# A change to a kernel

A Trainium2 kernel in Tile. Each change is traced through the code before it is run; then its result is given, and at the end why.

## The inputs

From the reference program:

~~~python
D_MODEL = 1024
BATCH = 1
SEQ = 512
DEPTH = 1
D_CONV = D_MODEL // 2
CONV_WIDTH = 31
GROUP_DIM = 64
N_HEADS = 8
N_KV_HEADS = 2
HEAD_DIM = 64
D_ATTN = N_HEADS * HEAD_DIM
D_KV = N_KV_HEADS * HEAD_DIM
WINDOW = 128
BLOCK = 128
D_IN = 2 * D_CONV + D_ATTN + 2 * D_KV
N_GROUPS = 4
EXPERTS_PER_GROUP = 8
N_EXPERTS = N_GROUPS * EXPERTS_PER_GROUP
TOP_K = 2
D_EXPERT = D_MODEL // 4
ALPHA = (2.0 * DEPTH) ** 0.25
BETA = (8.0 * DEPTH) ** -0.25
EPS = 1e-5
NEG_INF = -1e30
kernel_name = "hymba_conformer_swa_sink_hmoe_deepnorm_adaln"
_drawn_inputs = setup_inputs
def setup_inputs(seed: int = 0) -> dict:
    key = jax.random.key(seed)
    ks = jax.random.split(key, 32)
    L, D = DEPTH, D_MODEL
    nrm = lambda k, shp, s: jax.random.normal(k, shp, jnp.float32) * s
    col_scale = jnp.concatenate([
        jnp.full((2 * D_CONV,), BETA), jnp.ones((D_ATTN + D_KV,)), jnp.full((D_KV,), BETA)])
    return {
        "x": nrm(ks[0], (BATCH, SEQ, D), 1.0),
        "c": nrm(ks[1], (BATCH, D), 1.0),
        "w_ada": nrm(ks[2], (L, D, 6 * D), 0.5 * D ** -0.5),
        "b_ada": nrm(ks[3], (L, 6 * D), 0.02),
        "w_in": nrm(ks[4], (L, D, D_IN), D ** -0.5) * col_scale,
        "b_in": nrm(ks[5], (L, D_IN), 0.02),
        "conv_w": nrm(ks[6], (L, CONV_WIDTH, D_CONV), CONV_WIDTH ** -0.5),
        "conv_b": nrm(ks[7], (L, D_CONV), 0.02),
        "conv_ln_g": 1.0 + nrm(ks[8], (L, D_CONV), 0.02),
        "conv_ln_b": nrm(ks[9], (L, D_CONV), 0.02),
        "conv_out_g": 1.0 + nrm(ks[10], (L, D_CONV), 0.02),
        "sinks": nrm(ks[11], (L, N_HEADS), 0.5),
        "attn_out_g": 1.0 + nrm(ks[12], (L, D_ATTN), 0.02),
        "w_out": nrm(ks[13], (L, D_CONV + D_ATTN, D), (D_CONV + D_ATTN) ** -0.5 * BETA),
        "b_out": nrm(ks[14], (L, D), 0.02),
        "ln1_g": 1.0 + nrm(ks[15], (L, D), 0.02),
        "ln1_b": nrm(ks[16], (L, D), 0.02),
        "w_router_group": nrm(ks[17], (L, D, N_GROUPS), D ** -0.5),
        "b_router_group": nrm(ks[18], (L, N_GROUPS), 0.01),
        "w_router_expert": nrm(ks[19], (L, D, N_EXPERTS), D ** -0.5),
        "b_router_expert": nrm(ks[20], (L, N_EXPERTS), 0.01),
        "w_gate": nrm(ks[21], (L, N_EXPERTS, D, D_EXPERT), D ** -0.5 * BETA),
        "w_up": nrm(ks[22], (L, N_EXPERTS, D, D_EXPERT), D ** -0.5 * BETA),
        "w_down": nrm(ks[23], (L, N_EXPERTS, D_EXPERT, D), D_EXPERT ** -0.5 * BETA),
        "ln2_g": 1.0 + nrm(ks[24], (L, D), 0.02),
        "ln2_b": nrm(ks[25], (L, D), 0.02),
    }
def setup_inputs(seed=0):
    import zlib
    import numpy as np
    out = dict(_drawn_inputs(seed))
    spreads = {}
    factors = {'b_ada': 4.806,
     'b_in': 5.545,
     'conv_b': 7.882,
     'conv_ln_g': 8.0,
     'conv_ln_b': 8.0,
     'conv_out_g': 8.0,
     'sinks': 8.0,
     'attn_out_g': 8.0,
     'b_out': 8.0,
     'ln1_g': 2.848,
     'ln1_b': 2.85,
     'w_router_group': 4.556,
     'b_router_group': 8.0,
     'w_router_expert': 4.519,
     'b_router_expert': 8.0,
     'w_gate': 4.15,
     'w_up': 3.991,
     'w_down': 4.012,
     'ln2_g': 2.859,
     'ln2_b': 2.806}
    for name, (base, spread) in spreads.items():
        noise = np.random.default_rng([zlib.crc32(name.encode()), seed]).standard_normal(out[name].shape)
        drawn = base * np.exp(spread * noise) if base else spread * noise
        out[name] = __import__('jax').numpy.asarray(drawn.astype(out[name].dtype))
    for name, factor in factors.items():
        out[name] = (out[name] * factor).astype(out[name].dtype)
    return out
~~~

## The kernel

This version passes the check below. Parts that the changes do not touch are left out, as marked.

~~~python
from contextlib import ExitStack
import concourse.bass as bass
import concourse.tile as tile
from concourse import mybir
from concourse.masks import make_identity
from concourse._compat import with_exitstack
F32 = mybir.dt.float32
F32R = mybir.dt.float32r
BF = mybir.dt.bfloat16
F16 = mybir.dt.float16
I32 = mybir.dt.int32
U32 = mybir.dt.uint32
AF = mybir.ActivationFunctionType
ALU = mybir.AluOpType
ET = mybir.EngineType
AX = mybir.AxisListType
P = 128
SEQ = 512
D = 1024
NB = 4
KD = 8
NE = 32
FE = 256
DC = 512
TAPS = 31
ALPHA = 2.0 ** 0.25
EPS = 1e-5
BIGN = -1e30
NOSLOT = 4096.0
@with_exitstack
def hymba_block(ctx, tc, x, c, w_ada, b_ada, w_in, b_in, conv_w, conv_b, conv_ln_g, conv_ln_b,
                conv_out_g, sinks, attn_out_g, w_out, b_out, ln1_g, ln1_b, w_rg, b_rg, w_re, b_re,
                w_gate, w_up, w_down, ln2_g, ln2_b, out, dbg=None):
# ... lines 34 to 38 left out
    def pool(name, bufs=1, **kw):
        return ctx.enter_context(tc.tile_pool(name=name, bufs=bufs, **kw))
    cst = pool("cst")
# ... lines 42 to 44 left out
    ps1 = ExitStack()
# ... lines 46 to 50 left out
    pc1 = p1.enter_context(tc.tile_pool(name="cst1", bufs=1, side="right"))
    inp = ExitStack()
    pi = inp.enter_context(tc.tile_pool(name="inp", bufs=1, side="right"))
    def psA(name):
        return ps.tile([P, 512], F32, tag="A", name=name, bufs=4)
    def psB(name):
        return ps.tile([P, 512], F32, tag="B", name=name, bufs=2)
    def pstp(name):
        return ps.tile([P, 512], F32, tag="tp", name=name, bufs=2)
    def w4(name, dt=F32):
        return pr.tile([P, D], dt, tag="w4", name=name, bufs=4)
    def k2(name, dt=F32):
        return ph.tile([P, 512], dt, tag="k2", name=name, bufs=3)
    def bcast(ap, n):
        return bass.AP(tensor=ap.tensor, offset=ap.offset, ap=[[0, n]] + [list(a) for a in ap.ap])
    V, S, G = nc.vector, nc.scalar, nc.gpsimd
    class InOrder:
        def matmul(self, *a, **kw):
            return tc.keep_in_program_order(nc.tensor.matmul(*a, **kw))
        def transpose(self, *a, **kw):
            return tc.keep_in_program_order(nc.tensor.transpose(*a, **kw))
    T = InOrder()
# ... lines 73 to 93 left out
    xacc = cst.tile([P, NB, D], F32, name="xacc")
# ... lines 95 to 115 left out
    for key, src in (("bq", b_in[0, 1024:1536]), ("ag", attn_out_g[0])):
# ... lines 117 to 140 left out
    def load_ada0(i, h):
        def go(t):
            src = w_ada[4 * h * P:4 * (h + 1) * P, 0:2048].rearrange("(kk p) (v q n) -> p kk v q n", kk=4, v=2, q=4)
# ... lines 144 to 149 left out
    def load_in(c0, c1=None):
# ... lines 151 to 160 left out
    def load_quarter(i):
        cs = slice(i * 256, (i + 1) * 256)
# ... lines 163 to 177 left out
    ident = cst.tile([P, P], F32, name="ident")
# ... lines 179 to 192 left out
    onesb = pc1.tile([P, P], BF, name="onesb")
    V.memset(onesb, 1.0)
    triu = pc1.tile([P, P], BF, name="triu")
    G.affine_select(out=triu, in_=onesb, pattern=[[1, P]], compare_op=ALU.is_gt, fill=0.0,
                    base=0, channel_multiplier=-1)
    maskf = k2("maskf")[:, 0:256]
    V.memset(maskf, 0.0)
    G.affine_select(out=maskf[:, 0:128], in_=maskf[:, 0:128], pattern=[[1, P]],
                    compare_op=ALU.is_gt, fill=BIGN, base=0, channel_multiplier=-1)
    G.affine_select(out=maskf[:, 128:256], in_=maskf[:, 128:256], pattern=[[-1, P]],
                    compare_op=ALU.is_ge, fill=BIGN, base=0, channel_multiplier=1)
    maskb = pc1.tile([P, 256], BF, name="maskb")
    G.tensor_copy(maskb, maskf)
    iota1 = cst.tile([P, 800], F16, name="iota1")
    G.iota(iota1, pattern=[[1, 800]], base=0, channel_multiplier=0, allow_small_or_imprecise_dtypes=True)
    iota0 = pc1.tile([P, 32], F32, name="iota0")
    G.iota(iota0, pattern=[[1, 32]], base=0, channel_multiplier=0, allow_small_or_imprecise_dtypes=True)
# ... lines 210 to 216 left out
    tp = pstp("tp_stc")
# ... lines 218 to 227 left out
    col = pc1.tile([P, 64], F32, name="col")
# ... lines 229 to 232 left out
    def columns():
        tp = pstp("tp_stg")
        T.transpose(tp[:, 0:64], stg, ident[0:64, 0:64])
        V.tensor_copy(col, tp[:, 0:64])
        tp = pstp("tp_cw")
# ... lines 238 to 241 left out
    def x_t(k):
        tp = pstp("tp_x")
# ... lines 244 to 246 left out
    def ada0(acc, i, h):
        t = ck["a0", i, h].rearrange("p (kk n) -> p kk n", kk=4)
        for j in range(4):
            T.matmul(acc[j * 32:(j + 1) * 32, :], crep[:, 4 * h + j, :], t[:, j, :], start=h == 0, stop=h == 1,
                     tile_position=(0, j * 32))
# ... lines 252 to 254 left out
    def finish0(acc, i):
# ... lines 256 to 260 left out
        ks = slice(2 * i, 2 * i + 2)
# ... lines 262 to 277 left out
    units = []
# ... lines 279 to 286 left out
    def split(u, a):
# ... lines 288 to 291 left out
        for i, src in enumerate(srcs):
            cs = slice(i * w, (i + 1) * w)
# ... lines 294 to 299 left out
    def split4(u, i):
        src = units[u][1]()[0][:, 2 * i:2 * i + 2, :]
# ... lines 302 to 342 left out
    held = {}
    def post_ua(g, acc):
        held[g] = acc
    def post_ub(g, acc):
        sg = pm_.tile([P, 512], F32, tag="sg", name="sg", bufs=2)
        S.activation(sg, acc, AF.Sigmoid, bias=C("bu", 4 + g))
# ... lines 349 to 358 left out
        S.activation(kT, acc, AF.Identity, bias=C("bkv", 0))
    def post_v(acc):
        vT = pm_.tile([P, 512], F32, tag="sg", name="vT", bufs=2)
        S.activation(vT, acc, AF.Identity, bias=C("bkv", 1))
        held["v"] = vT
        RW.done()
    def v_t():
        tp = pstp("tp_v")
# ... lines 367 to 464 left out
    T = nc.tensor
# ... lines 466 to 481 left out
    pr0 = rws.enter_context(tc.tile_pool(name="rows0", bufs=1, side="right", reuse_waits="tile"))
    row = {}
    att = ExitStack()
    pa_ = att.enter_context(tc.tile_pool(name="att", bufs=1, reuse_waits="tile"))
# ... lines 486 to 500 left out
    def rstd(pm, nm, rt=None, bias=epst):
# ... lines 502 to 504 left out
        S.activation(rt, rt, AF.Exp, scale=-0.5)
# ... lines 506 to 512 left out
    def scores(b, h):
        k0, ks = keys(b)
# ... lines 515 to 524 left out
    def maxima(b, h):
# ... lines 526 to 529 left out
        nm, es, rs = st_[b, "s"]
        hs = slice(4 * h, 4 * h + 4)
# ... lines 532 to 536 left out
    def exponentials(b, h):
        k0 = keys(b)[0]
        nm, es, rs = st_[b, "s"]
# ... lines 540 to 545 left out
    def denominators(b):
        nm, es, rs = st_[b, "s"]
        V.tensor_add(rs, rs, es)
        V.scalar_tensor_tensor(rs, rs, EPS, rs, op0=ALU.mult, op1=ALU.mult)
    def weights_t(b):
        k0 = keys(b)[0]
        ex = st_[b, "ex"]
        for kt in range(k0, 2):
            for s in range(2):
                tp = pstp("tp_p")
# ... lines 556 to 627 left out
    Yd = dram.tile([2 * SEQ, D], F32, name="Yd")
# ... lines 629 to 656 left out
    for i, src in enumerate((flat[1, 1024:2048], ln1_b[0])):
# ... lines 658 to 665 left out
    V.tensor_scalar(sc2, sc2, 1.0, None, op0=ALU.add)
# ... lines 667 to 701 left out
    row["lg"] = pr0.tile([P, D], F32, tag="rw", name="rlg")
    nc.sync.dma_start(row["lg"], bcast(ln1_g[0], P))
    S.activation(row["lg"], row["lg"], AF.Copy, scale=ALPHA)
    wo = [ck["wo", i // 2][:, (i % 2) * D:(i % 2 + 1) * D].rearrange("p (c k) -> p c k", k=KD) for i in range(KD)]
    pr = rws.enter_context(tc.tile_pool(name="rows", bufs=1, side="right", reuse_waits="tile"))
    slots = [grp[0], grp[1]]
    W = {}
    loads = [(q, i) for q in range(8) for i in range(6)]
    nld = [0]
    def load_group(t, q, i, eng=None):
        eng = eng or nc.sync
        if i < 4:
            t = t.rearrange("p (j m k f) -> p j m (k f)", j=4, m=2, k=2)
            for m, w in enumerate((w_gate, w_up)):
# ... lines 716 to 723 left out
    def emit_loads(upto):
        while nld[0] < min(upto, len(loads)):
            q, i = loads[nld[0]]
            W[q, i] = load_group(slots[nld[0] % NG], q, i)
            nld[0] += 1
    emit_loads(2)
    xhd = dram.tile([SEQ, D], F32, name="xhd")
    Aall = pc1.tile([P, NB, 32], BF, name="Aall")
    def small(nm, n, dt=F32):
        return pr.tile([P, n], dt, tag=f"s_{nm}{n}", name=nm, bufs=2 if nm in ("mv", "ve", "nmr", "st", "dd") else 1)
    sx = {}
    def oproj(b, hf, mids={}):
        if hf == 0:
            sx[b, "st"] = small("st", 12)
            sx[b, "xh"] = pr.tile([P, D], F32, name=f"xh{b}")
        po = psA("po")
        for i, k in enumerate([4, 5, 6, 7, 0, 1, 2, 3]):
# ... lines 741 to 744 left out
        xv = sx[b, "xh"].rearrange("t (k p) -> t p k", p=P)[:, :, 4 * hf:4 * hf + 4]
        tv = xacc[:, b, :].rearrange("t (p k) -> t p k", k=KD)[:, :, 4 * hf:4 * hf + 4]
        V.tensor_tensor(xv, po.rearrange("t (c k) -> t c k", k=4), tv, op=ALU.add)
        V.bn_stats(sx[b, "st"][:, hf * 6:(hf + 1) * 6], sx[b, "xh"][:, hf * 512:(hf + 1) * 512])
    def moments(b):
# ... lines 750 to 752 left out
        V.tensor_scalar(ve, mv[:, 1:2], EPS / ALPHA ** 2, None, op0=ALU.add)
        rst = small(f"rst{b}", 1)
        G.tensor_tensor(rst, ve, mhalf, op=ALU.pow)
        nmr = small("nmr", 1)
        V.scalar_tensor_tensor(nmr, mv[:, 0:1], -1.0, rst, op0=ALU.mult, op1=ALU.mult)
        lgb = small(f"lgb{b}", 40)
        V.scalar_tensor_tensor(lgb, csb, nmr, brb, op0=ALU.mult, op1=ALU.add)
        sx[b, "n"] = rst, nmr, lgb
    def normal(b):
        xh = sx[b, "xh"]
        S.activation(xh, xh, AF.Identity, bias=sx[b, "n"][1], scale=sx[b, "n"][0])
        nc.sync.dma_start(xhd[b * P:(b + 1) * P, :], xh)
    def residual1(b):
        tv = xacc[:, b, :].rearrange("t (p k) -> t p k", k=KD)
        G.tensor_tensor(tv, sx[b, "xh"].rearrange("t (k p) -> t p k", p=P),
                        row["lg"].rearrange("t (p k) -> t p k", k=KD), op=ALU.mult)
    def transposed(b, hf):
        xh = sx[b, "xh"]
        if hf == 0:
            sx[b, "xhT"] = pr.tile([P, KD, P], F32, tag="xhT", name="xhT")
        tp = pstp("tp_h")
        for q in range(4):
            T.transpose(tp[:, q * P:(q + 1) * P], xh[:, (4 * hf + q) * P:(4 * hf + q + 1) * P], ident)
        S.copy(sx[b, "xhT"][:, 4 * hf:4 * hf + 4, :].rearrange("p k t -> p (k t)"), tp)
    def logits(b, ks=range(KD)):
        for k in ks:
            T.matmul(pls[:, b, :], sx[b, "xhT"][:, k, :], wr[:, k, :], start=k == 0, stop=k == KD - 1)
    rt_ = {}
    def choose(bs):
# ... lines 782 to 784 left out
        for i, b in enumerate(bs):
            V.scalar_tensor_tensor(lg[:, i, :], pls[:, b, :], sx[b, "n"][0], sx[b, "n"][2], op0=ALU.mult, op1=ALU.add)
# ... lines 787 to 795 left out
        V.tensor_tensor(om, iota0[:, None, 0:4].to_broadcast([P, n, 4]), gf[:, :, None].to_broadcast([P, n, 4]),
                        op=ALU.not_equal)
        em = small("em", 32 * n).rearrange("p (b c) -> p b c", b=n)
        for i in range(n):
            V.scalar_tensor_tensor(em[:, i, :].rearrange("p (g e) -> p g e", g=4),
                                   om[:, i, :, None].to_broadcast([P, 4, 8]), BIGN,
                                   lg[:, i, 8:40].rearrange("p (g e) -> p g e", g=4), op0=ALU.mult, op1=ALU.add)
# ... lines 803 to 811 left out
        V.tensor_tensor(E, iota0[:, None, :].to_broadcast([P, 2 * n, 32]), ef[:, :, None].to_broadcast([P, 2 * n, 32]),
                        op=ALU.is_equal)
        Ev = E.rearrange("p (b k) e -> p b k e", k=2)
        V.tensor_add(Aall[:, b0:b0 + n, :], Ev[:, :, 0, :], Ev[:, :, 1, :])
        dd = small("dd", 6 * n).rearrange("p (b c) -> p b c", b=n)
        V.tensor_sub(dd[:, :, 0:4], lg[:, :, 0:4], g8[:, :, 0:1].to_broadcast([P, n, 4]))
        V.tensor_sub(dd[:, :, 4:6], e8[:, :, 0:2], e8[:, :, 0:1].to_broadcast([P, n, 2]))
        rt_[b0] = dd
    def exps(b):
        S.activation(rt_[b], rt_[b], AF.Exp)
    def rank(bs):
        for b in bs:
            T.matmul(prk[:, b, :], triu, Aall[:, b, :], start=True, stop=b == 0, skip_group_check=True)
            for bb in range(b):
                T.matmul(prk[:, b, :], onesb, Aall[:, bb, :], start=False, stop=bb == b - 1, skip_group_check=True)
    def first_slots(bs):
# ... lines 828 to 832 left out
        rt = k2("rt")[:, 0:64 * n].rearrange("p (b k e) -> p b k e", b=n, k=2)
        V.tensor_mul(rt, Ev, prk[:, b0:b0 + n, None, :].to_broadcast([P, n, 2, 32]))
        V.tensor_reduce(rk, rt.rearrange("p b k e -> p (b k) e"), axis=AX.X, op=ALU.add)
        R = R32[:, 2 * b0:2 * (b0 + n), :]
        V.tensor_tensor(R, iota0[:, None, :].to_broadcast([P, 2 * n, 32]), rk[:, :, None].to_broadcast([P, 2 * n, 32]),
                        op=ALU.is_equal)
        Lt = Ltok[:, 2 * b0:2 * (b0 + n), :]
        V.tensor_tensor(Lt, E, s4[:, b0:b0 + n, :, 0].rearrange("p b k -> p (b k)")[:, :, None]
                        .to_broadcast([P, 2 * n, 32]), op=ALU.mult)
    def slots0(bs):
        for b in bs:
            for k in range(2):
                c = 2 * b + k
                for j in range(4):
                    T.matmul(psl[j * 32:(j + 1) * 32, 0:8], R32[:, c, :], Ltok[:, c, 8 * j:8 * j + 8],
                             start=c == 0, stop=c == 7, tile_position=(0, j * 32), skip_group_check=True)
    def gates(bs):
# ... lines 850 to 853 left out
        V.tensor_reduce(gs, dd[:, :, 0:4], axis=AX.X, op=ALU.add)
        es = small("es", n)
        V.tensor_reduce(es, dd[:, :, 4:6], axis=AX.X, op=ALU.add)
# ... lines 857 to 859 left out
        V.tensor_mul(w2, dd[:, :, 4:6], es[:, :, None].to_broadcast([P, n, 2]))
        V.tensor_copy(s4[:, b0:b0 + n, :, 1].bitcast(F32R), w2)
        V.tensor_sub(s4[:, b0:b0 + n, :, 2], w2, s4[:, b0:b0 + n, :, 1])
    def tables(b):
        L = pr.tile([P, 2, 32], F32, tag="L", name="L", bufs=2)
        V.tensor_tensor(L, Eall[:, 2 * b:2 * b + 2, :], s4[:, b, :, 3:4].to_broadcast([P, 2, 32]), op=ALU.mult)
        def products():
            for k in range(2):
                c = 2 * b + k
                for j in range(4):
                    T.matmul(psl[j * 32:(j + 1) * 32, 8:16], R32[:, c, :], L[:, k, 8 * j:8 * j + 8],
                             start=False, stop=c == 7, tile_position=(0, j * 32), skip_group_check=True)
        return products
    def first_rows(bs):
        n = len(bs)
        cs = slice(2 * bs[0], 2 * (bs[0] + n))
# ... lines 876 to 878 left out
        o2 = k2("o2")[:, 0:256 * n].rearrange("p (c j r) -> p c j r", j=4, r=32)
        V.tensor_tensor(o2, Eall[:, cs, :].rearrange("p c (j q) -> p c j q", q=8)[:, :, :, 0:1].to_broadcast([P, 2 * n, 4, 32]),
                        R32[:, cs, None, :].to_broadcast([P, 2 * n, 4, 32]), op=ALU.mult)
        ov = o2.rearrange("p (b k) j r -> p b k (j r)", k=2)
        V.tensor_add(OH[:, bs[0]:bs[0] + n, :], ov[:, :, 0, :], ov[:, :, 1, :])
    def gather0(b, ks=range(KD)):
        for k in ks:
            T.matmul(xg0[k // 4][:, (k % 4) * P:(k % 4 + 1) * P], sx[b, "xh"][:, k * P:(k + 1) * P], OH[:, b, :],
                     start=b == 0 and k % 4 == 0, stop=b == NB - 1, skip_group_check=True)
    rtt = pc1.tile([P, D], F32, tag="bm", name="rtt")
    OH = rtt[:, 0:512].rearrange("p (b s) -> p b s", b=NB)
# ... lines 890 to 892 left out
    rkall = pr.tile([P, 2 * NB], F32, name="rkall")
    oproj(0, 0)
    att_out(2)
    psm = psB("psm")
    prk = psm[:, 0:128].rearrange("p (b e) -> p b e", b=NB)
    pcn = psm[:, 128:160]
    pls = psm[:, 192:352].rearrange("p (b c) -> p b c", b=NB)
# ... lines 900 to 907 left out
    def tabs(b):
        if b >= 0:
            slots0([b])
            done[b]()
    for b in range(1, NB):
        if b > 1:
            gates([b - 2])
            done[b - 2] = tables(b - 2)
        oproj(b, 0, {3: lambda: (transposed(b - 1, 1), weights_t(3) if b == 1 else None),
                     6: lambda: (logits(b - 1), normal(b - 1), residual1(b - 1))})
        if b == 1:
            values(3)
        choose([b - 1])
        exps(b - 1)
        oproj(b, 1, {1: lambda: tabs(b - 2), 4: lambda: transposed(b, 0), 6: lambda: (
            rank([b - 1]), first_slots([b - 1]), first_rows([b - 1]), logits(b, range(4)) if b == NB - 1 else None)})
        if b == 1:
            att_rms(3)
            att_out(3)
            att.close()
            mid.close()
            ringB = pool("ringB", reuse_waits="tile")
            slots += [ringB.tile([P, 4096], F32, name=f"grpB{i}") for i in range(NGB)]
            emit_loads(len(slots))
            psl = psA("psl")[:, 0:32]
        moments(b)
    xg0 = [psA("xg0"), psA("xg1")]
    gather0(0, range(4))
    transposed(3, 1)
    gather0(0, range(4, KD))
    logits(3, range(4, KD))
    normal(3)
    choose([3])
    gather0(1)
    gather0(2, range(4))
    rank([3])
    gather0(2, range(4, KD))
    exps(3)
    S.preload_act_table_set("silu_and_others")
    first_slots([3])
    first_rows([3])
    gates([2])
    gather0(3)
    xt0 = cst.tile([P, KD, P], F32, name="xt0")
    for k in range(KD):
        src = xg0[k // 4][:, (k % 4) * P:(k % 4 + 1) * P]
        if k < 4:
            V.tensor_scalar(xt0[:, k, :], src, Gc[:, k:k + 1], Bc[:, k:k + 1], op0=ALU.mult, op1=ALU.add)
        else:
            S.activation(xt0[:, k, :], src, AF.Identity, bias=Bc[:, k:k + 1], scale=Gc[:, k:k + 1])
# ... lines 958 to 968 stand in the diff
        V.scalar_tensor_tensor(kf, pcn, lim, kf, op0=ALU.is_gt, op1=ALU.add)
    X = cst.tile([P, 5, 8], F32, name="X")
# ... lines 971 to 1066 stand in the diff
    slots += [ringC.tile([P, 4096], F32, name=f"grpC{i}") for i in range(NGC)]
# ... lines 1068 to 1077 stand in the diff
                             bounds_check=SEQ - 1, oob_is_err=False)
# ... lines 1079 to 1104 stand in the diff
                k = 4 * hf + q
                if q % 2:
                    S.activation(xt[:, k, :], tp[:, q * P:(q + 1) * P], AF.Identity, bias=Bc[:, k:k + 1],
                                 scale=Gc[:, k:k + 1])
                else:
# ... lines 1110 to 1161 stand in the diff
        with tc.If(value(56, ENG + [ET.SP], NU) > 2):
            for q in range(8):
                n = value(q, ENG + [ET.SP], NU)
                for g in range(2, NU):
# ... lines 1166 to 1221 stand in the diff
    def residual(b, n):
# ... lines 1223 to 1251 stand in the diff
        return fsm[:, nfs[0] - n:nfs[0]]
    def f_add(b, n):
# ... lines 1254 to 1272 stand in the diff
        mv = f_small(2)
        V.bn_aggr(mv, st)
# ... lines 1275 to 1285 stand in the diff
            V.scalar_tensor_tensor(t[:, fs], pcs[b][n], mv[:, 0:1], ln2r[:, 0, fs], op0=ALU.subtract, op1=ALU.mult)
        if b < NB - 1:
# ... lines 1288 to 1293 stand in the diff
                V.scalar_tensor_tensor(t[:, fs], t[:, fs], rst, ln2r[:, 1, fs], op0=ALU.mult, op1=ALU.add)
                nc.sync.dma_start(out[b * P:(b + 1) * P, fs], t[:, fs])
TCK = dict(schedule_with_timeline_sim=True)
NPT = 12
VF = (4,) * 8 + (4, 3) * 5 + (0, 0)
PF = (2, 3) * 8 + (2, 2, 2, 2)
WARM = (512, 256, 512)
UB = 3
UM = 0
NGB = 3
# ... lines 1304 to 1310 stand in the diff
_OUTS = [((1, 512, 1024), 'float32')]
def kernel(**inputs):
    import numpy as _np
    import concourse.bacc as _bacc
    from concourse.bass_utils import run_bass_kernel_spmd as _run
    nc = _bacc.Bacc("TRN2", target_bir_lowering=False, num_devices=1)
    arrays, args = {}, []
    for name in _INS:
        a = _np.ascontiguousarray(inputs[name])
        arrays[f"in_{name}_dram"] = a
        args.append(nc.dram_tensor(f"in_{name}_dram", a.shape, mybir.dt.from_np(a.dtype), kind="ExternalInput").ap())
    for i, (shape, dtype) in enumerate(_OUTS):
        dt = mybir.dt.from_np(_np.dtype(dtype))
        args.append(nc.dram_tensor(f"out_{i}_dram", shape, dt, kind="ExternalOutput").ap())
    with tile.TileContext(nc, **TCK) as tc:
        hymba_block(tc, *args)
    r = _run(nc, [arrays], core_ids=[0])
    return r.results[0]["out_0_dram"]
~~~

## The check

Each version is built for the chip and then run in the instruction-level simulator with its race detector on. The run must end, and the outputs must be finite and agree with the reference within bounds. A version can fail by a data race, a semaphore race, a deadlock, NaN or inf, wrong values, a read of memory that it has not written, or a refusal by the build. The simulator fills memory that was never written with NaN and refuses most reads of bytes that still belong to an earlier tile. Tile gives a tile its slot at its first write; tiles of one tag take their slots in the order in which the code first writes them, while other ready work may be reordered; a deadlock over slots is found when the kernel is built.

## Change 1, to the kernel above

~~~diff
--- before.py
+++ after.py
@@ -958,11 +958,39 @@
     slots += grp[2:]
     emit_loads(len(slots))
     residual1(3)
-    for b in range(NB):
-        T.matmul(pcn, onesb, Aall[:, b, :], start=b == 0, stop=b == NB - 1, skip_group_check=True)
     done[2] = tables(2)
     gates([3])
     done[3] = tables(3)
+    gu0 = psA("gu0")
+    def gate_up0(ks):
+        for k in ks:
+            for j in range(4):
+                T.matmul(gu0[j * 32:(j + 1) * 32, :], xt0[:, k, j * 32:(j + 1) * 32], W[0, k // 2][:, j, :, k % 2, :],
+                         start=k == 0, stop=k == KD - 1, tile_position=(0, j * 32))
+    gate_up0(range(2))
+    tabs(2)
+    tabs(3)
+    for b in range(NB):
+        T.matmul(pcn, onesb, Aall[:, b, :], start=b == 0, stop=b == NB - 1, skip_group_check=True)
+    gate_up0(range(2, KD))
+    NS = 72
+    tk = cst.tile([P, NS], F32, name="tk")
+    gt = cst.tile([P, NS], F32, name="gt")
+    idg = cst.tile([P, NS], I32, name="idg")
+    ids = cst.tile([P, NS], I32, name="ids")
+    ixf = cst.tile([P, NS], F32, name="ixf")
+    def index(c0, c1):
+        cs = slice(c0, c1)
+        n = c1 - c0
+        ix = ixf[:, 0:n]
+        V.tensor_scalar(ix, tk[:, cs], 0.0, NOSLOT, op0=ALU.is_equal, op1=ALU.mult)
+        V.scalar_tensor_tensor(ix, tk[:, cs], -1.0, ix, op0=ALU.add, op1=ALU.add)
+        V.tensor_copy(ids[:, cs], ix)
+        V.tensor_scalar(tk[:, cs], ix, SEQ - 0.5, -float(SEQ), op0=ALU.is_gt, op1=ALU.mult)
+        V.tensor_add(tk[:, cs], tk[:, cs], ix)
+        V.tensor_copy(idg[:, cs], tk[:, cs])
+    V.tensor_copy(tk[:, 0:8], psl[:, 0:8])
+    index(0, 8)
     kf = cst.tile([P, 32], F32, name="kf")
     V.tensor_scalar(kf, pcn, 32.5, None, op0=ALU.is_gt)
     for lim in (160.5, 288.5, 416.5):
@@ -971,96 +999,17 @@
     V.memset(X[:, 0, :], 0.0)
     for j in range(4):
         V.tensor_add(X[:, j + 1, :], X[:, j, :], kf[:, 8 * j:8 * j + 8])
-    cnt = cst.tile([P, 57], I32, name="cnt")
-    lf = cst.tile([P, 57], F32, name="lf")
-    V.tensor_copy(lf[:, 0:8], X[:, 4, :])
-    V.tensor_reduce(lf[:, 56:57], X[:, 4, :], axis=AX.X, op=ALU.max)
-    for g in range(NU):
-        lg_ = lf[:, 8 + 8 * g:16 + 8 * g]
-        V.tensor_scalar(lg_, X[:, 1, :], g + 0.5, None, op0=ALU.is_lt)
-        for j in (2, 3):
-            V.scalar_tensor_tensor(lg_, X[:, j, :], g + 0.5, lg_, op0=ALU.is_lt, op1=ALU.add)
-    V.tensor_copy(cnt, lf)
     xe_ = k2("xe")[:, 0:256].rearrange("p (c e) -> p c e", c=8)
     V.tensor_mul(xe_, Eall, X[:, 0:4, :].rearrange("p j q -> p (j q)")[:, None, :].to_broadcast([P, 8, 32]))
-    rq = pr.tile([P, 8], F32, name="rq")
+    rq = cst.tile([P, 8], F32, name="rq")
     V.tensor_reduce(rq, xe_, axis=AX.X, op=ALU.add)
     V.scalar_tensor_tensor(rq, rkall, 31.5, rq, op0=ALU.is_gt, op1=ALU.mult)
     V.scalar_tensor_tensor(rq, rq, 128.0, rkall, op0=ALU.mult, op1=ALU.add)
-    Eq = pr.tile([P, 8, 8], F32, name="Eq")
+    Eq = k2("Eq")[:, 0:64].rearrange("p (c q) -> p c q", c=8)
     V.tensor_reduce(Eq, Eall.rearrange("p c (j q) -> p c q j", j=4), axis=AX.X, op=ALU.add)
-    Lq = pr.tile([P, 8, 4, 8], F32R, name="Lq")
+    Lq = cst.tile([P, 8, 4, 8], F32R, name="Lq")
     V.tensor_tensor(Lq, Eq[:, :, None, :].to_broadcast([P, 8, 4, 8]),
                     s4.rearrange("p b k a -> p (b k) a")[:, :, :, None].to_broadcast([P, 8, 4, 8]), op=ALU.mult)
-    ptab = psB("ptab")
-    def unit_table(c):
-        R, R2 = k2("R", F32R), k2("R2", F32R)[:, 0:256]
-        V.tensor_scalar(R, iota1[:, 32:544], rq[:, c:c + 1], None, op0=ALU.is_equal)
-        V.tensor_scalar(R2, iota1[:, 544:800], rq[:, c:c + 1], None, op0=ALU.is_equal)
-        L = Lq[:, c].rearrange("p a q -> p (a q)")
-        T.matmul(ptab[0:32, :], L, R, start=c == 0, stop=c == 7, skip_group_check=True)
-        T.matmul(ptab[32:64, 0:256], L.bitcast(F32), R2.bitcast(F32), start=c == 0, stop=c == 7, tile_position=(0, 32),
-                 skip_group_check=True)
-    gu0 = psA("gu0")
-    def gate_up0(ks):
-        for k in ks:
-            for j in range(4):
-                T.matmul(gu0[j * 32:(j + 1) * 32, :], xt0[:, k, j * 32:(j + 1) * 32], W[0, k // 2][:, j, :, k % 2, :],
-                         start=k == 0, stop=k == KD - 1, tile_position=(0, j * 32))
-    ENG = [ET.PE, ET.Activation, ET.DVE, ET.Pool]
-    def value(c, engines, most):
-        return nc.values_load(cnt[0:1, c:c + 1], min_val=0, max_val=most, engines=engines,
-                              skip_runtime_bounds_check_because="counts of 512 tokens")
-    gate_up0(range(2))
-    tabs(2)
-    tabs(3)
-    gate_up0(range(2, 4))
-    NS = 72
-    tk = cst.tile([P, NS], F32, name="tk")
-    gt = cst.tile([P, NS], F32, name="gt")
-    idg = cst.tile([P, NS], I32, name="idg")
-    ids = cst.tile([P, NS], I32, name="ids")
-    ixf = k2("ixf")[:, 0:2 * NS].rearrange("p (i s) -> p i s", i=2)
-    def index(c0, c1):
-        cs = slice(c0, c1)
-        V.tensor_scalar(ixf[:, 0, cs], tk[:, cs], 0.0, NOSLOT, op0=ALU.is_equal, op1=ALU.mult)
-        V.scalar_tensor_tensor(ixf[:, 0, cs], tk[:, cs], -1.0, ixf[:, 0, cs], op0=ALU.add, op1=ALU.add)
-        V.tensor_copy(ids[:, cs], ixf[:, 0, cs])
-        V.tensor_scalar(ixf[:, 1, cs], tk[:, cs], SEQ + 0.5, -float(SEQ), op0=ALU.is_gt, op1=ALU.mult)
-        V.tensor_add(tk[:, cs], tk[:, cs], ixf[:, 1, cs])
-        V.tensor_add(ixf[:, 0, cs], ixf[:, 0, cs], ixf[:, 1, cs])
-        V.tensor_copy(idg[:, cs], ixf[:, 0, cs])
-    V.tensor_copy(tk[:, 0:8], psl[:, 0:8])
-    V.tensor_copy(gt[:, 0:8], psl[:, 8:16])
-    index(0, 8)
-    gate_up0(range(4, 6))
-    for c in range(8):
-        unit_table(c)
-        if c == 3:
-            gate_up0(range(6, KD))
-    tab = k2("tab")[0:64]
-    V.tensor_copy(tab[:, 0:256], ptab[0:64, 0:256])
-    S.copy(tab[0:32, 256:512], ptab[0:32, 256:512])
-    psx = pstp("tp_sx")
-    for g in range(4):
-        n = 64 if g < 2 else 32
-        T.transpose(psx[:, g * 64:g * 64 + n], tab[0:n, g * P:(g + 1) * P], ident[0:n, 0:n])
-    a0 = k2("a0")[:, 0:FE]
-    S.activation(a0, gu0[:, 0:FE], AF.Silu)
-    V.tensor_mul(a0, a0, gu0[:, FE:2 * FE])
-    xsl = k2("xsl")[:, 0:256].rearrange("p (g a q) -> p g a q", g=8, a=4)
-    V.memset(xsl[:, 6:8], 0.0)
-    for h, n in ((0, 4), (1, 2)):
-        V.tensor_copy(xsl[:, 4 * h:4 * h + n].rearrange("p g a q -> p g (a q)"),
-                      psx[:, 0:256].rearrange("p (g h c) -> p h g c", h=2, c=32)[:, h, 0:n, :])
-    V.tensor_copy(tk[:, 8:NS].rearrange("p (g q) -> p g q", q=8), xsl[:, :, 0, :])
-    index(8, NS)
-    V.tensor_add(gt[:, 8:NS].rearrange("p (g q) -> p g q", q=8), xsl[:, :, 1, :], xsl[:, :, 2, :])
-    at0 = cst.tile([P, 2, P], F32, name="at0")
-    tp = pstp("tp_a0")
-    for k in range(2):
-        T.transpose(tp[:, k * P:(k + 1) * P], a0[:, k * P:(k + 1) * P], ident)
-        V.tensor_copy(at0[:, k, :], tp[:, k * P:(k + 1) * P])
     rws.close()
     p1.close()
     ringC = pool("ringC", side="right", reuse_waits="tile")
@@ -1068,10 +1017,9 @@
     assert len(slots) == NG
     mg = pool("mg", side="right", reuse_waits="tile")
     mo = pool("mo", side="right", reuse_waits="tile")
+    emit_loads(NG)
     xgb = mg.tile([P, D], F32, name="xgb")
     xgx = [mg.tile([P, D], F32, name=f"xgx{i}") for i in range(2)]
-    for t in [xgb] + xgx:
-        G.memset(t, 0.0)
     def gather(col, t):
         G.indirect_dma_start(out=t, out_offset=None, in_=xhd,
                              in_offset=bass.IndirectOffsetOnAxis(ap=idg[:, col:col + 1], axis=0),
@@ -1079,26 +1027,83 @@
     def scatter(col, t):
         G.indirect_dma_start(out=Yd, out_offset=bass.IndirectOffsetOnAxis(ap=ids[:, col:col + 1], axis=0),
                              in_=t, in_offset=None, bounds_check=2 * SEQ - 1, oob_is_err=False)
+    G.memset(xgb, 0.0)
     gather(1, xgb)
-    for g in range(2):
-        gather(8 + 8 * g, xgx[g])
-    ps1.close()
-    pe = pool("pe", space=bass.MemoryType.PSUM, reuse_waits="tile")
-    def psR(name):
-        return pe.tile([P, 512], F32, tag="r", name=name, bufs=7)
-    def spread(r, n):
-        pb = psR("pb")
+    for t in xgx:
+        G.memset(t, 0.0)
+    g2r = mo.tile([P, D], F32, name="g2r")
+    def spread(pb, r, n):
         for j in range(4):
             i = 8 * r + 4 * n + j
             T.matmul(pb[:, j * P:(j + 1) * P], ident[0:16, i:i + 1].to_broadcast([16, P]), rws4, start=j == 0, stop=j == 3,
                      skip_group_check=True)
         return pb
-    g2r = mo.tile([P, D], F32, name="g2r")
-    emit_loads(NG)
-    def to_xt(xg, nm="x"):
-        xt = xt0 if nm == "b" else mo.tile([P, KD, P], F32, tag="xtx", name="xtx", bufs=2)
+    def ab(name):
+        return mo.tile([P, FE], F32, tag="ab", name=name, bufs=3)
+    for n in range(2):
+        S.copy(g2r[:, n * 512:(n + 1) * 512], spread(pstp("pb"), 0, n))
+    a0 = ab("a0")
+    S.activation(a0, gu0[:, 0:FE], AF.Silu)
+    V.tensor_mul(a0, a0, gu0[:, FE:2 * FE])
+    at0 = mo.tile([P, 2, P], F32, tag="atb", name="at0")
+    tp = pstp("tp_a0")
+    for k in range(2):
+        T.transpose(tp[:, k * P:(k + 1) * P], a0[:, k * P:(k + 1) * P], ident)
+        V.tensor_copy(at0[:, k, :], tp[:, k * P:(k + 1) * P])
+    V.tensor_copy(gt[:, 0:8], psl[:, 8:16])
+    py0 = [psA("py0") for n in range(2)]
+    for n in range(2):
+        for k in range(2):
+            for j in range(4):
+                T.matmul(py0[n][j * 32:(j + 1) * 32, :], at0[:, k, j * 32:(j + 1) * 32],
+                         W[0, 4 + k][:, j, n * 512:(n + 1) * 512], start=k == 0, stop=k == 1, tile_position=(0, j * 32))
+    ptab = psB("ptab")
+    def unit_table(c):
+        R = mo.tile([P, D], F32, tag="ys", name="R", bufs=2).bitcast(F32R)[:, 0:768]
+        V.tensor_scalar(R, iota1[:, 32:800], rq[:, c:c + 1], None, op0=ALU.is_equal)
+        L = Lq[:, c].rearrange("p a q -> p (a q)")
+        T.matmul(ptab[0:32, :], L, R[:, 0:512], start=c == 0, stop=c == 7, skip_group_check=True)
+        T.matmul(ptab[32:64, 0:256], L.bitcast(F32), R[:, 512:768].bitcast(F32), start=c == 0, stop=c == 7,
+                 tile_position=(0, 32), skip_group_check=True)
+    for c in range(8):
+        unit_table(c)
+    cnt = cst.tile([P, 57], I32, name="cnt")
+    lf = mo.tile([P, D], F32, tag="xtx", name="lf", bufs=2)
+    V.tensor_copy(lf[:, 0:8], X[:, 4, :])
+    V.tensor_reduce(lf[:, 56:57], X[:, 4, :], axis=AX.X, op=ALU.max)
+    l3 = lf[:, 64:64 + 144]
+    V.tensor_tensor(l3.rearrange("p (g j q) -> p g j q", g=NU, j=3), X[:, None, 1:4, :].to_broadcast([P, NU, 3, 8]),
+                    iota1[:, 0:NU, None, None].to_broadcast([P, NU, 3, 8]), op=ALU.is_le)
+    V.tensor_reduce(lf[:, 8:56].rearrange("p (g q) -> p g q", q=8), l3.rearrange("p (g j q) -> p g q j", g=NU, j=3),
+                    axis=AX.X, op=ALU.add)
+    V.tensor_copy(cnt, lf[:, 0:57])
+    tab = mo.tile([P, D], F32, tag="xtx", name="tab", bufs=2)[0:64, 0:512]
+    V.tensor_copy(tab[:, 0:256], ptab[0:64, 0:256])
+    S.copy(tab[0:32, 256:512], ptab[0:32, 256:512])
+    psx = pstp("tp_sx")
+    for g in range(4):
+        n = 64 if g < 2 else 32
+        T.transpose(psx[:, g * 64:g * 64 + n], tab[0:n, g * P:(g + 1) * P], ident[0:n, 0:n])
+    V.memset(tk[:, 56:72], 0.0)
+    pv_ = psx[:, 0:256].rearrange("p (g h a q) -> p h g a q", h=2, a=4, q=8)
+    for h, n in ((0, 4), (1, 2)):
+        cs = slice(8 + 32 * h, 8 + 32 * h + 8 * n)
+        V.tensor_copy(tk[:, cs].rearrange("p (g q) -> p g q", q=8), pv_[:, h, 0:n, 0, :])
+    index(8, NS)
+    for h, n in ((0, 4), (1, 2)):
+        cs = slice(8 + 32 * h, 8 + 32 * h + 8 * n)
+        gv = gt[:, cs].rearrange("p (g q) -> p g q", q=8)
+        V.tensor_copy(gv, pv_[:, h, 0:n, 1, :])
+        V.tensor_add(gv, gv, pv_[:, h, 0:n, 2, :])
+    for g in range(2):
+        gather(8 + 8 * g, xgx[g])
+    ENG = [ET.PE, ET.Activation, ET.DVE, ET.Pool]
+    def value(c, engines, most):
+        return nc.values_load(cnt[0:1, c:c + 1], min_val=0, max_val=most, engines=engines,
+                              skip_runtime_bounds_check_because="counts of 512 tokens")
+    def to_xt(xg, ps_, xt):
         for hf in range(2):
-            tp = psR("tp_g")
+            tp = ps_("tp_g")
             for q in range(4):
                 T.transpose(tp[:, q * P:(q + 1) * P], xg[:, (4 * hf + q) * P:(4 * hf + q + 1) * P], ident)
             for q in range(4):
@@ -1110,52 +1115,58 @@
                     V.tensor_scalar(xt[:, k, :], tp[:, q * P:(q + 1) * P], Gc[:, k:k + 1], Bc[:, k:k + 1],
                                     op0=ALU.mult, op1=ALU.add)
         return xt
-    def act_t(gu, at):
-        a = mo.tile([P, FE], F32, tag="ab", name="ab", bufs=2)
-        tp = psR("tp_a")
-        for h in range(2):
-            hs = slice(h * P, (h + 1) * P)
-            S.activation(a[:, hs], gu[:, h * P:(h + 1) * P], AF.Silu)
-            V.tensor_mul(a[:, hs], a[:, hs], gu[:, FE + h * P:FE + (h + 1) * P])
-        return a, tp
-    def act_t2(a, tp, at):
-        for k in range(2):
-            T.transpose(tp[:, k * P:(k + 1) * P], a[:, k * P:(k + 1) * P], ident)
-            V.tensor_copy(at[:, k, :], tp[:, k * P:(k + 1) * P])
+    def unit_xt(xg, ps_):
+        return to_xt(xg, ps_, mo.tile([P, D], F32, tag="xtx", name="xtx", bufs=2).rearrange("p (k n) -> p k n", k=KD))
     def scaled(pys, gate):
         ys = mo.tile([P, D], F32, tag="ys", name="ys", bufs=2)
         for n in range(2):
             fs = slice(n * 512, (n + 1) * 512)
             V.scalar_tensor_tensor(ys[:, fs], pys[n], gate, g2r[:, fs], op0=ALU.mult, op1=ALU.mult)
         return ys
-    def unit(q, g, w, xg):
-        col = 8 + 8 * g + q
-        lane = value(col, [ET.PE], 3)
-        xt = to_xt(xg)
+    scatter(0, scaled(py0, gt[:, 0:1]))
+    to_xt(xgb, pstp, xt0)
+    gather(2, xgb)
+    xu = unit_xt(xgx[0], pstp)
+    gather(8 + 1, xgx[0])
+    ps1.close()
+    pe = pool("pe", space=bass.MemoryType.PSUM, reuse_waits="tile")
+    def psR(name):
+        return pe.tile([P, 512], F32, tag="r", name=name, bufs=7)
+    def act(gu):
+        a = ab("ab")
+        for h in range(2):
+            hs = slice(h * P, (h + 1) * P)
+            S.activation(a[:, hs], gu[:, h * P:(h + 1) * P], AF.Silu)
+            V.tensor_mul(a[:, hs], a[:, hs], gu[:, FE + h * P:FE + (h + 1) * P])
+        return a
+    def act_t(a, tag):
+        at = mo.tile([P, 2, P], F32, tag=tag, name=tag)
+        tp = psR("tp_a")
+        for k in range(2):
+            T.transpose(tp[:, k * P:(k + 1) * P], a[:, k * P:(k + 1) * P], ident)
+            V.tensor_copy(at[:, k, :], tp[:, k * P:(k + 1) * P])
+        return at
+    def unit_up(q, g, w, xt):
+        lane = value(8 + 8 * g + q, [ET.PE], 3)
         gu = psR("gu")
         for k in range(KD):
             T.matmul(gu, xt[:, k, :], w(q, k // 2)[:, bass.ds(lane, 1), :, k % 2, :].rearrange("p o m f -> p (o m) f"),
                      start=k == 0, stop=k == KD - 1)
-        at = mo.tile([P, 2, P], F32, tag="at", name="at")
-        act_t2(*act_t(gu, at), at)
+        return lane, act(gu)
+    def unit_down(q, g, w, lane, a):
+        col = 8 + 8 * g + q
+        at = act_t(a, "at")
         pys = [psR("py") for n in range(2)]
         for k in range(2):
             wk = w(q, 4 + k)[:, bass.ds(lane, 1), :].rearrange("p o n -> p (o n)")
             for n in range(2):
                 T.matmul(pys[n], at[:, k, :], wk[:, n * 512:(n + 1) * 512], start=k == 0, stop=k == 1)
         scatter(col, scaled(pys, gt[:, col:col + 1]))
-    def units(q):
-        n = nq[q]
-        w = lambda q, i: W[q, i]
-        with tc.If(n > 0):
-            unit(q, 0, w, xgx[0])
-            with tc.If(n > 1):
-                unit(q, 1, w, xgx[1])
     def rest():
         nw = [0]
         def w(q, i):
             if (q, i) not in got:
-                t = slots[(len(loads) + nw[0] % 2) % NG]
+                t = slots[(len(loads) - 6 + nw[0] % 2) % NG]
                 nw[0] += 1
                 got[q, i] = load_group(t, q, i, S)
             return got[q, i]
@@ -1166,56 +1177,22 @@
                     got = {}
                     with tc.If(n > g):
                         gather(8 + 8 * g + q, xgx[g % 2])
-                        unit(q, g, w, xgx[g % 2])
-    def base(q, xt):
-        last = q == 7
-        gu = pe.tile([P, 512], F32, name="gub") if q else gu0
-        def gate_up(ks):
-            for k in ks:
-                for j in range(4):
-                    T.matmul(gu[j * 32:(j + 1) * 32, :], xt[:, k, j * 32:(j + 1) * 32], W[q, k // 2][:, j, :, k % 2, :],
-                             start=k == 0, stop=k == KD - 1, tile_position=(0, j * 32))
-        def down(py, n, ks):
-            for k in ks:
-                for j in range(4):
-                    T.matmul(py[j * 32:(j + 1) * 32, :], at[:, k, j * 32:(j + 1) * 32],
-                             W[q, 4 + k][:, j, n * 512:(n + 1) * 512], start=k == 0, stop=k == 1,
-                             tile_position=(0, j * 32))
-        if q == 0:
-            at = at0
-            for n in range(2):
-                S.copy(g2r[:, n * 512:(n + 1) * 512], spread(0, n))
-        else:
-            gate_up(range(KD))
-            at = mo.tile([P, 2, P], F32, name="atb")
-            a = act_t(gu, at)
-        if q and not last:
-            nxt = to_xt(xgb, "b")
-            gather(q + 2, xgb) if q < 6 else None
-        if q:
-            act_t2(*a, at)
-        if last:
-            oh = mo.tile([P, SEQ], F32, name="oh")
-            V.tensor_scalar(oh, iota1[:, 0:SEQ], 1.0, tk[:, q:q + 1], op0=ALU.add, op1=ALU.is_equal)
-            for n in range(2):
-                pb = spread(1, n)
-                for b in range(NB):
-                    xv = xacc[:, b, n * 512:(n + 1) * 512]
-                    V.scalar_tensor_tensor(xv, pb, ALPHA, xv, op0=ALU.mult, op1=ALU.add)
-            for b in range(NRES):
-                gathered(b)
-            nxt = [[residual(b, n) for n in range(2)] for b in range(NRES)]
+                        unit_down(q, g, w, *unit_up(q, g, w, unit_xt(xgx[g % 2], psR)))
+    def base_up(q):
+        gu = pe.tile([P, 512], F32, name="gub")
+        for k in range(KD):
+            for j in range(4):
+                T.matmul(gu[j * 32:(j + 1) * 32, :], xt0[:, k, j * 32:(j + 1) * 32], W[q, k // 2][:, j, :, k % 2, :],
+                         start=k == 0, stop=k == KD - 1, tile_position=(0, j * 32))
+        return act(gu)
+    def base_down(q, at):
         pys = [psR("py") for n in range(2)]
-        for k, n in ((0, 0), (1, 0), (0, 1), (1, 1)) if last else ((0, 0), (0, 1), (1, 0), (1, 1)):
-            down(pys[n], n, [k])
-        ys = scaled(pys, gt[:, q:q + 1])
-        if last:
-            return nxt, oh, ys
-        scatter(q, ys)
-        if q == 0:
-            nxt = to_xt(xgb, "b")
-            gather(2, xgb)
-        return nxt
+        for k, n in ((0, 0), (0, 1), (1, 0), (1, 1)):
+            for j in range(4):
+                T.matmul(pys[n][j * 32:(j + 1) * 32, :], at[:, k, j * 32:(j + 1) * 32],
+                         W[q, 4 + k][:, j, n * 512:(n + 1) * 512], start=k == 0, stop=k == 1,
+                         tile_position=(0, j * 32))
+        return pys
     def gathered(b):
         for k in range(2):
             V.tensor_add(xacc[:, b, :], xacc[:, b, :], yv[k][:, b, :])
@@ -1223,29 +1200,61 @@
         pc = psR("pc")
         T.matmul(pc, ident, xacc[:, b, n * 512:(n + 1) * 512], start=True, stop=False, skip_group_check=True)
         return pc
-    nq = {}
+    def shift1():
+        for n in range(2):
+            pb = spread(psR("pb"), 1, n)
+            for b in range(NB):
+                xv = xacc[:, b, n * 512:(n + 1) * 512]
+                V.scalar_tensor_tensor(xv, pb, ALPHA, xv, op0=ALU.mult, op1=ALU.add)
     ln2r = slots[(len(loads) + 2) % NG][:, 0:2 * D].rearrange("p (i n) -> p i n", i=2)
-    xt = xt0
+    got_w = lambda q, i: W[q, i]
     for q in range(8):
-        nq[q] = value(q, ENG, NU)
-        if q == 7:
-            units(q)
-            rest()
-            yv = []
-            for k in range(2):
-                yv.append(slots[(len(loads) + k) % NG].rearrange("p (b n) -> p b n", b=NB))
-            for b in range(NB):
-                for k in range(2):
-                    nc.sync.dma_start(yv[k][:, b, :], Yd[k * SEQ + b * P:k * SEQ + (b + 1) * P, :])
-            for i, src in enumerate((ln2_g[0], ln2_b[0])):
-                nc.sync.dma_start(ln2r[:, i, :], bcast(src, P))
-        xt = base(q, xt)
-        if q < 7:
-            units(q)
-            for g in range(2):
-                gather(8 + 8 * g + q + 1, xgx[g])
-            emit_loads(NG + 6 * (q + 1))
-    fsm = mo.tile([P, FE], F32, tag="ab", name="fsm", bufs=2)
+        last = q == 7
+        n = value(q, ENG, NU)
+        if q:
+            a = base_up(q)
+        u = {}
+        with tc.If(n > 0):
+            u[0] = unit_up(q, 0, got_w, xu)
+            with tc.If(n > 1):
+                u[1] = unit_up(q, 1, got_w, unit_xt(xgx[1], psR))
+        emit_loads(NG + 6 * q + 4)
+        if not last:
+            gather(8 + 8 + q + 1, xgx[1])
+            if q:
+                to_xt(xgb, psR, xt0)
+                if q < 6:
+                    gather(q + 2, xgb)
+        if q:
+            at = act_t(a, "atb")
+        if q and not last:
+            xu = unit_xt(xgx[0], psR)
+            if q < 6:
+                gather(8 + q + 2, xgx[0])
+        if q:
+            ys = scaled(base_down(q, at), gt[:, q:q + 1])
+            if not last:
+                scatter(q, ys)
+        with tc.If(n > 0):
+            unit_down(q, 0, got_w, *u[0])
+            with tc.If(n > 1):
+                unit_down(q, 1, got_w, *u[1])
+        emit_loads(NG + 6 * q + 6)
+        if q == 0:
+            xu = unit_xt(xgx[0], psR)
+            gather(8 + 2, xgx[0])
+        if q == 3:
+            shift1()
+    oh = mo.tile([P, D], F32, tag="xtx", name="oh", bufs=2)[:, 0:SEQ]
+    V.tensor_scalar(oh, iota1[:, 0:SEQ], tk[:, 7:8], None, op0=ALU.is_equal)
+    rest()
+    yv = [slots[(len(loads) + k) % NG].rearrange("p (b n) -> p b n", b=NB) for k in range(2)]
+    for b in range(NB):
+        for k in range(2):
+            nc.sync.dma_start(yv[k][:, b, :], Yd[k * SEQ + b * P:k * SEQ + (b + 1) * P, :])
+    for i, src in enumerate((ln2_g[0], ln2_b[0])):
+        nc.sync.dma_start(ln2r[:, i, :], bcast(src, P))
+    fsm = ab("fsm")
     nfs = [0]
     def f_small(n):
         nfs[0] += n
@@ -1254,19 +1263,17 @@
         fs = slice(n * 512, (n + 1) * 512)
         G.tensor_tensor(xacc[:, b, fs], xacc[:, b, fs], ln2r[:, 1, fs], op=ALU.add)
         nc.sync.dma_start(out[b * P:(b + 1) * P, fs], xacc[:, b, fs])
-    pcs, oh, ys = xt
-    def total(b, n):
-        T.matmul(pcs[b][n], oh[:, b * P:(b + 1) * P], ys[:, n * 512:(n + 1) * 512], start=False, stop=True,
-                 skip_group_check=True)
-    for b in range(NRES):
+    pcs = {}
+    def total(b):
+        gathered(b)
+        pcs[b] = [residual(b, n) for n in range(2)]
         for n in range(2):
-            total(b, n)
+            T.matmul(pcs[b][n], oh[:, b * P:(b + 1) * P], ys[:, n * 512:(n + 1) * 512], start=False, stop=True,
+                     skip_group_check=True)
+    total(0)
     for b in range(NB):
-        if b >= NRES:
-            gathered(b)
-            pcs.append([residual(b, n) for n in range(2)])
-            for n in range(2):
-                total(b, n)
+        if b < NB - 1:
+            total(b + 1)
         st = f_small(12)
         for n in range(2):
             V.bn_stats(st[:, n * 6:(n + 1) * 6], pcs[b][n])
@@ -1275,11 +1282,7 @@
         ve = f_small(1)
         V.tensor_scalar(ve, mv[:, 1:2], EPS, None, op0=ALU.add)
         rst = f_small(1)
-        if b:
-            f_add(b - 1, 0)
         G.tensor_tensor(rst, ve, mhalf, op=ALU.pow)
-        if b:
-            f_add(b - 1, 1)
         t = xacc[:, b, :]
         for n in range(2):
             fs = slice(n * 512, (n + 1) * 512)
@@ -1288,6 +1291,7 @@
             for n in range(2):
                 fs = slice(n * 512, (n + 1) * 512)
                 S.activation(t[:, fs], t[:, fs], AF.Copy, scale=rst)
+                f_add(b, n)
         else:
             for n in range(2):
                 fs = slice(n * 512, (n + 1) * 512)
@@ -1304,7 +1308,6 @@
 NGC = 2
 NG = 4 + NGB + NGC
 NU = 6
-NRES = 2
 _INS = ['x', 'c', 'w_ada', 'b_ada', 'w_in', 'b_in', 'conv_w', 'conv_b', 'conv_ln_g', 'conv_ln_b',
         'conv_out_g', 'sinks', 'attn_out_g', 'w_out', 'b_out', 'ln1_g', 'ln1_b', 'w_router_group',
         'b_router_group', 'w_router_expert', 'b_router_expert', 'w_gate', 'w_up', 'w_down', 'ln2_g', 'ln2_b']
~~~

### Trace

1. Hunks in order.
   - Hunk 1: `pcn` matmuls move behind `tabs(2)`, `tabs(3)`; `gu0` (tag A) is defined earlier; `tk`, `gt`, `idg`, `ids`, `ixf` move up; `index` is rewritten.
   - Hunk 2: `rq`, `Lq` go to `cst`, `Eq` to a `k2` slice; `cnt`, the unit tables and the `tk`/`gt` fill move below `rws.close()` and `p1.close()`.
   - Hunk 3: `emit_loads(NG)` moves up; memsets are interleaved with gathers.
   - Hunk 4: `spread` takes a bank; q=0's down product uses `py0` in tag A; `R` uses tag `ys`, `lf` and `tab` use tag `xtx`.
   - Hunks 5 to 7: a unit is split into `unit_up` and `unit_down`, in separate `If` blocks; `rest` uses other slots.
   - Hunk 7: new q loop, `shift1`, `oh` in tag `xtx`, `fsm` in tag `ab`.
   - Hunks 8 to 11: `total` per b, `f_add(b, n)` in place, `NRES` removed.

2. `index`. A filled slot holds tk = r+1, with r in 0..1023. ix becomes r, so `ids` = r. The old test was tk > 512.5; the new one is ix > 511.5, the same set. tk then becomes r mod 512 and `idg` copies it. For an empty slot, tk = 0 gives ix = 4095, `ids` = 4095 and `idg` = 3583. Bounds are `2 * SEQ - 1` and `SEQ - 1`, so both are skipped. The meaning of tk shifted by one; its late reader is `oh`, now `iota1[:, 0:SEQ]` equal to `tk[:, 7:8]`, without the add of 1.0. An empty 3583 matches nothing in 0..511. The shift is consistent.

3. PSUM flags. Does the late `pcn` group (start at b=0) destroy something? `first_mm` clears bits over the bank, not data, as the Trainium skill's PSUM page states. `prk` and `pls` share that bank, but `rank([3])` and `logits(3, range(4, KD))` are emitted earlier and have finished accumulating. `gu0` and `psl` are other tiles, hence other banks. `psl` starts at c == 0 only, and c=4..7 come in `tabs(2)` and `tabs(3)`, before the late `pcn` group. The `pcn` move harms no open group.

4. Tag A has 4 slots: `psl`, `xg0`, `xg1`, `gu0`, then two `py0`. `xg0` and `xg1` end with the `xt0` fill, so both `py0` fit while `psl` and `gu0` may still be live. Their first writes are n=0, n=1, matching creation. `gt[:, 0:8]` reads `psl[:, 8:16]` after both `tabs`, before `ps1.close()`. Tag tp has two slots: each `pb`, `tp_a0`, `tp_sx` and `tp_g` is consumed by the instructions right after it. Later, `pe` is 7 banks plus `gub`, 8 in all.

5. Names after the two closes. `unit_table` reads `Lq`, `rq`, `iota1`: all `cst`. `X`, `kf`, `tk`, `gt`, `xt0`, `ident` are `cst`. `Eq`, `xe_`, `Eall`, `s4` and `rkall` are last read before `rws.close()`. `rws4`, `Gc` and `Bc` were read after these closes in the earlier text as well, so their storage outlives them; their definitions are left out. No printed new read falls into a closed pool.

6. Unit table. `R` is 768 columns from `iota1[:, 32:800]`; 0:512 feeds rows 0..31 of `ptab`, 512:768 feeds rows 32..63, columns 0..255. Values match the former split 32:544 and 544:800. The producer writes float32r through the bitcast view, and the second product views both operands as F32, as before. `tab` is written on [0:64, 0:256] and [0:32, 256:512]; transposes read n = 64 for g=0,1 and n = 32 for g=2,3, so exactly written bytes. In `psx`, h=1 exists at g=0,1 only, and `pv_[:, 1, 0:2]` reads just those.

7. Fill of `tk` and `gt`. h=0 covers columns 8..39 and h=1 covers 40..55; 56..71 of `tk` come from the memset. Is `gt[:, 56:72]` ever read unwritten? The largest column is 8+8*5+7 = 55, so no. `V.tensor_add(gv, gv, pv_...)` has one PSUM input, which the PSUM page allows.

8. Counts. l3 has 6*3*8 = 144 elements in `lf[:, 64:208]`. X ≤ g equals the old X < g+0.5 for integers. Columns 0:8, 8:56 and 56 are all written before `V.tensor_copy(cnt, lf[:, 0:57])`. The views have three free dimensions, like `o2`, which is built in the passing code. `cnt` is written before the first `value`.

9. Weight ring, NG = 9. Load m overwrites load m-9. `emit_loads(NG + 6 * q + 4)` ends at m = 6q+12, replacing load 6q+3 = W[q, 3]; every up product of q precedes it. W[q, 4] and W[q, 5] go only after both `unit_down` calls, by `emit_loads(NG + 6 * q + 6)`. q=0: loads to 12, then 14. q=3: to 30, then 32. q=7: capped at 48. q+1 needs through 6q+11, available. The first `py0` needs loads 4 and 5, inside the first seven. `rest` uses 42%9 = 6 and 7, old W[7, 0] and W[7, 1], already consumed; `yv` uses 3 and 4, `ln2r` 5. These are disjoint.

10. Gather pipeline. `xgb`: gather 1, transposed into `xt0` after `gate_up0`, then gather 2; q=1 runs `base_up`, then rewrites `xt0` with 2 and gathers 3; q=5 gathers 7; q=6 makes q=7's `xt0`. `xgx[0]`: column 8, then 9, then 10 at the end of q=0; q=1 gathers 11; q=5 gathers 15; q=6 makes the last `xu`. `xgx[1]`: 16, then 17 after q=0's upper block, up to 23 at q=6. All three are memset before their first gather, so skipped rows are finite, and their gate is zero.

11. Slots of shared tags in program order. `xtx` (2): lf, tab, xu, the inner tile of unit 1, next xu; at most xu plus one is live. Then `oh` holds one and each `rest` unit takes the other. `ys` (2): eight `R`, the first ys, then up to three per q; q=7's `ys` holds one to the end, leaving one for units. `ab` (3): the base a, u[0], u[1] are exactly three; `act_t(a, "atb")` ends the base one and `unit_down` the others. `fsm` needs 4*16 = 64 of 256 columns. No allocation waits on a later instruction.

12. Crossing an `If`. `u[0]` holds an SBUF tile and a PE register from the first `If(n > 0)`, used in a second with the same n; u[1] likewise under n > 1. A taken second block implies a taken first, since n is not reassigned within the iteration. How registers live across such blocks in the builder is not printed, so no fault can be drawn from it.

13. Tail. `shift1` at q=3 scales into `xacc` before `gathered` and after `residual1`, the former arithmetic. `total(b + 1)` precedes the use of `pcs[b]`: four banks of seven. The write to `xacc[:, b, :]` follows the `ident` product that read it. `f_add(b, n)` follows its scale by `rst`; b=3 takes the other branch.

14. Space. `cst` gains Lq 1024, rq 32, ixf 288 and loses at0 1024, lf 228: about 92 bytes. `mo` goes from 26 KiB to 25 KiB. Growth is too small to sum further.

15. Weighing. No certain fault appears. The riskiest new access is the tile and lane carried from one `If` to the next; `with tc.If(n > 0)` on the unchanged n closes it for the data. Next is reuse of `xtx` and `ys`, which step 11 closes. The forecast is a pass, with leftover risk in builder treatment of the split blocks.

Verdict before the run: it passes the check (chance of passing: 77 in 100).

### Result

The version deadlocked.

~~~text
DeadlockException: Deadlock detected!
Tile ys_4165 (needed by I-4152, BassTileConditionalBlock from kernel.py::1238) is waiting for a slot of tag 'ys' (without tag= or offset=, a tile's tag is its name) of pool 'mo' (bufs=2); only 1 of that tag's slots is held (by ys_4149), but this control-flow block can't start until as many are free as its body uses.
If the tiles on a line above must be live at the same time, raise bufs= for their tag or give some of them another tag.
  line 1328, in kernel: with tile.TileContext(nc, **TCK) as tc:
~~~

## Why change 1 failed

Another version passed the same check. Against the failing version (the hunks that bear on the fault; 3 others are left out):

~~~diff
--- before.py
+++ after.py
@@ -1117,8 +1117,9 @@
         return xt
     def unit_xt(xg, ps_):
         return to_xt(xg, ps_, mo.tile([P, D], F32, tag="xtx", name="xtx", bufs=2).rearrange("p (k n) -> p k n", k=KD))
-    def scaled(pys, gate):
-        ys = mo.tile([P, D], F32, tag="ys", name="ys", bufs=2)
+    def scaled(pys, gate, ys=None):
+        if ys is None:
+            ys = mo.tile([P, D], F32, tag="ys", name="ys", bufs=2)
         for n in range(2):
             fs = slice(n * 512, (n + 1) * 512)
             V.scalar_tensor_tensor(ys[:, fs], pys[n], gate, g2r[:, fs], op0=ALU.mult, op1=ALU.mult)
@@ -1232,20 +1236,20 @@
             if q < 6:
                 gather(8 + q + 2, xgx[0])
         if q:
-            ys = scaled(base_down(q, at), gt[:, q:q + 1])
+            ys = scaled(base_down(q, at), gt[:, q:q + 1], xt0.rearrange("p k n -> p (k n)") if last else None)
             if not last:
                 scatter(q, ys)
         with tc.If(n > 0):
-            unit_down(q, 0, got_w, *u[0])
+            unit_down(q, 0, got_w, lane[0], u[0])
             with tc.If(n > 1):
-                unit_down(q, 1, got_w, *u[1])
+                unit_down(q, 1, got_w, lane[1], u[1])
         emit_loads(NG + 6 * q + 6)
         if q == 0:
             xu = unit_xt(xgx[0], psR)
             gather(8 + 2, xgx[0])
         if q == 3:
             shift1()
-    oh = mo.tile([P, D], F32, tag="xtx", name="oh", bufs=2)[:, 0:SEQ]
+    oh = xgb[:, 0:SEQ]
     V.tensor_scalar(oh, iota1[:, 0:SEQ], tk[:, 7:8], None, op0=ALU.is_equal)
     rest()
     yv = [slots[(len(loads) + k) % NG].rearrange("p (b n) -> p b n", b=NB) for k in range(2)]
~~~

The base result of q=7 is written by `ys = scaled(base_down(q, at), gt[:, q:q + 1])` into tag `ys` (bufs=2). It is not scattered, and its reader is the tail product in `total(b)`, so it stays live. The next block, `with tc.If(n > 0):` around `unit_down(q, 0, ...)` and the nested `unit_down(q, 1, ...)`, creates one `ys` in each call, two in its body.

The deciding rule comes from the message: a control-flow block "can't start until as many are free as its body uses". Two are needed, and ys_4149 holds one of two, so the block waits for a release that comes only after it. That q is 7 is likely: the message prints no q, but for smaller q the base `ys` ends at `scatter(q, ys)`.

The first hunk shown lets `scaled` take a buffer. The second passes `xt0` for the last q, so both `ys` slots are free. `xt0` was last read by `base_up(7)`, so this is a cure. The second hunk also moves `oh` from tag `xtx` to `xgb`. Held across `rest()`, it was likely a second stall of the same kind (not run), since that block creates many `xtx` tiles.

In the passing kernel `units(q)` and `rest()` came before `base` at q=7, so no `ys` or `oh` was held there.

On a chip. The build stops while the instructions are being ordered, so no program exists and nothing reaches a chip.

The trace in hindsight. Step 11 went wrong. It found the held tile, "q=7's `ys` holds one to the end, leaving one for units", and closed it with "No allocation waits on a later instruction". It assumed that the two units inside the `If` could take the remaining slot in turn, as in straight code. A Tile `If` block is scheduled as one discrete unit. Counting `ys` tiles in the body gives two, against one free, and the holder's reader, `total`, is printed after the block.

The same false assumption closed `oh`: "`oh` holds one and each `rest` unit takes the other". The passing version does not have that hold, since `oh` is a view of `xgb`.

Step 15 named the tile and lane carried between `If` blocks as riskiest and said that step 11 closes `ys`. The passing version still carries the `u[0]` and `u[1]` tiles across, while its lanes are passed apart from them, as `lane[0]` and `lane[1]`; where they are loaded is not printed. Whether the lane edit was needed alone is not run. The recounts in steps 9 and 14 hold.

To carry over. When a change keeps a tile of a tag live across a Tile `If` block, add the slots of that tag that the whole body uses, nested blocks included, to those held outside by readers after the block, and compare with bufs. The body's slots are its tiles of the tag, but no more than bufs: `rest()` creates many `ys` tiles in one block and passes with two slots when none is held outside. Reuse inside the body does not lower that count here: two units needed two free slots.
